# A change to a kernel

A Trainium2 kernel in Tile. Each change is traced through the code before it is run; then its result is given, and at the end why.

## The inputs

From the reference program:

~~~python
D_MODEL = 1024
BATCH = 1
SEQ = 1024
DEPTH = 2
CHUNK = 64
Q_BLOCK = 128
N_A_LAYERS = DEPTH // 2
N_B_LAYERS = DEPTH - N_A_LAYERS
HEAD_DIM = 64
FOX_HEADS = D_MODEL // HEAD_DIM
DIFF_HEADS = D_MODEL // (2 * HEAD_DIM)
DIFF_V_DIM = 2 * HEAD_DIM
D_FF = 2816
CONV_WIDTH = 3
ROPE_THETA = 10000.0
LN_EPS = 1e-5
RMS_EPS = 1e-5
DN_ALPHA = (2 * DEPTH) ** 0.25
DN_BETA = (8 * DEPTH) ** -0.25
kernel_name = 'yoco_fox_diffattn_convffn_deepnorm'
_drawn_inputs = setup_inputs
def setup_inputs(seed: int = 0) -> dict:
    key = jax.random.key(seed)
    ks = jax.random.split(key, 20)
    d = D_MODEL
    f32 = jnp.float32
    nrm = lambda k, shape, sc: jax.random.normal(k, shape, f32) * sc
    return {
        'x': jax.random.normal(ks[0], (BATCH, SEQ, d), f32),
        'a_w_in': nrm(ks[1], (N_A_LAYERS, d, 3 * d + FOX_HEADS), d ** -0.5),
        'a_b_f': jax.random.uniform(ks[2], (N_A_LAYERS, FOX_HEADS), f32, 1.0, 6.0),
        'a_w_out': nrm(ks[3], (N_A_LAYERS, d, d), DN_BETA * d ** -0.5),
        'kv_w': nrm(ks[4], (d, 2 * DIFF_HEADS * HEAD_DIM + DIFF_HEADS * DIFF_V_DIM), d ** -0.5),
        'b_w_q': nrm(ks[5], (N_B_LAYERS, d, 2 * DIFF_HEADS * HEAD_DIM), d ** -0.5),
        'b_lambda': nrm(ks[6], (N_B_LAYERS, 4, HEAD_DIM), 0.1),
        'b_subln_g': 1.0 + nrm(ks[7], (N_B_LAYERS, DIFF_V_DIM), 0.02),
        'b_w_out': nrm(ks[8], (N_B_LAYERS, DIFF_HEADS * DIFF_V_DIM, d), DN_BETA * d ** -0.5),
        'ffn_w_in': nrm(ks[9], (DEPTH, d, 2 * D_FF), d ** -0.5),
        'ffn_conv_w': nrm(ks[10], (DEPTH, CONV_WIDTH, 2 * D_FF), CONV_WIDTH ** -0.5),
        'ffn_conv_b': nrm(ks[11], (DEPTH, 2 * D_FF), 0.02),
        'ffn_w_out': nrm(ks[12], (DEPTH, D_FF, d), DN_BETA * D_FF ** -0.5),
        'ln_attn_g': 1.0 + nrm(ks[13], (DEPTH, d), 0.02),
        'ln_attn_b': nrm(ks[14], (DEPTH, d), 0.02),
        'ln_ffn_g': 1.0 + nrm(ks[15], (DEPTH, d), 0.02),
        'ln_ffn_b': nrm(ks[16], (DEPTH, d), 0.02),
    }
def setup_inputs(seed=0):
    import zlib
    import numpy as np
    out = dict(_drawn_inputs(seed))
    spreads = {}
    factors = {'b_subln_g': 8.0, 'ffn_conv_b': 5.87}
    for name, (base, spread) in spreads.items():
        noise = np.random.default_rng([zlib.crc32(name.encode()), seed]).standard_normal(out[name].shape)
        drawn = base * np.exp(spread * noise) if base else spread * noise
        out[name] = __import__('jax').numpy.asarray(drawn.astype(out[name].dtype))
    for name, factor in factors.items():
        out[name] = (out[name] * factor).astype(out[name].dtype)
    return out
~~~

## The kernel

This version passes the check below. Parts that the changes do not touch are left out, as marked.

~~~python
import math
from contextlib import ExitStack
import numpy as np
import concourse.bass as bass
from concourse import mybir
from concourse.masks import make_identity
from concourse._compat import with_exitstack
F32 = mybir.dt.float32
F32R = mybir.dt.float32r
AF = mybir.ActivationFunctionType
ALU = mybir.AluOpType
AX = mybir.AxisListType
# ... lines 13 to 16 left out
P = 128
S = 1024
D = 1024
KT = D // P
NT = S // P
HD = 64
NHA = 16
NHB = 8
FF = 2816
NH = FF // P
EPS = 1e-5
ALPHA = 4 ** 0.25
# ... lines 29 to 34 left out
        self.at = {}
    def run(self, *streams):
        live = [dict(gen=g, total=t, ahead=a, done=0.0, cond=None, first=f) for g, t, a, f in streams]
# ... lines 38 to 61 left out
    def after(self, key, lat=0.0):
        return lambda: None if key not in self.at else self.at[key] + lat
def plain(gen):
    for _ in gen:
        pass
def take(gen, n):
    for _ in range(n):
        c = next(gen, None)
        if c is None:
            return
        yield c
@with_exitstack
def trunk_kernel(ctx, tc, A):
    nc = tc.nc
    f32 = lambda ap: ap.bitcast(F32)
    def move(out, in_):
        nc.sync.dma_start(out=f32(out) if out.dtype == F32R else out, in_=f32(in_) if in_.dtype == F32R else in_)
    def pools(*names, side=None):
        st = ExitStack()
        kw = {"side": side} if side else {}
        return st, [st.enter_context(tc.tile_pool(name=n, bufs=1, reuse_waits="tile", **kw)) for n in names]
    const = ctx.enter_context(tc.tile_pool(name="const", bufs=1))
    shift = ctx.enter_context(tc.tile_pool(name="shift", bufs=1))
    nc.gpsimd.memset(shift.tile([P, 8], F32, name="shift0"), 0.0)
    right = ctx.enter_context(tc.tile_pool(name="right", bufs=1, side="right"))
    nc.gpsimd.memset(right.tile([P, 32], F32, name="shift2"), 0.0)
    wpool = ctx.enter_context(tc.tile_pool(name="wpool", bufs=3))
    shift = ctx.enter_context(tc.tile_pool(name="shift2", bufs=1))
    nc.gpsimd.memset(shift.tile([P, 8], F32, name="shift1"), 0.0)
    sm = ctx.enter_context(tc.tile_pool(name="sm", bufs=6))
    psum = ctx.enter_context(tc.tile_pool(name="psum", bufs=2, space=PSUM))
    wide = []
    def psum_phase():
        st = ExitStack()
        wide[:] = [st.enter_context(tc.tile_pool(name="psum_w", bufs=2, space=PSUM))]
        return st
    dram = ctx.enter_context(tc.tile_pool(name="dram", bufs=1, space=DRAM))
    made = wpool.tile([P, 3, P], F32, name="made", tag="raw", bufs=2)
# ... lines 100 to 118 left out
    qk_scale = const.tile([P, 1], F32, name="qk_scale")
# ... lines 120 to 123 left out
    def new_x(pool):
        for s in range(2):
            both = pool.tile([P, 2, KT, 512], F32R, name=f"x{s}", tag=f"xs{s}")
# ... lines 127 to 140 left out
    def split_w(src, eng, n=1024, into=None, first=0):
        raw = wpool.tile([P, n], F32, name="raw", tag="raw", bufs=2)
        if into is None:
            into = (wpool.tile([P, n], F32R, name="whi", tag="whi"), wpool.tile([P, n], F32R, name="wlo", tag="wlo"))
# ... lines 145 to 149 left out
    def mm3_steps(ps, pairs, every, cost, first=True, last=True, joined=False):
# ... lines 151 to 159 left out
    def mm3(ps, pairs, first=True, last=True, joined=False):
# ... lines 161 to 164 left out
    def moments(y, halves=None):
        st = sm.tile([P, 2, 6], F32, name="st", tag="st", bufs=3)
# ... lines 167 to 176 left out
    def layer_norm(y, g_bc, b_bc, out=None, spread=False, halves=None):
        mean, rs = moments(y, halves)
        if spread:
            nm = sm.tile([P, 1], F32, name="nm", tag="nm", bufs=3)
            nc.gpsimd.tensor_scalar(nm, mean, rs, -1.0, ALU.mult, ALU.mult)
            nc.scalar.activation(y, y, AF.Identity, bias=nm, scale=rs)
            nc.vector.tensor_tensor(y, y, g_bc, ALU.mult)
            nc.gpsimd.tensor_tensor(y, y, b_bc, ALU.add)
        else:
            nc.vector.scalar_tensor_tensor(y, y, mean, g_bc, ALU.subtract, ALU.mult)
            for c in (slice(0, 512), slice(512, D)) if halves else (slice(0, D),):
                nc.vector.scalar_tensor_tensor(y[:, c], y[:, c], rs, b_bc[:, c], ALU.mult, ALU.add)
                if halves and out is not None:
                    nc.sync.dma_start(out=out[:, c], in_=y[:, c])
        if out is not None and (spread or not halves):
            nc.sync.dma_start(out=out, in_=y)
    def bank(tag, name, shape=(P, 512)):
        return (wide[0] if tag == "S" else psum).tile(list(shape), F32, name=name, tag=tag, bufs=4 if tag == "S" else 2)
    def x_from(y, t, tags="TT"):
        s, o = divmod(t * P, 512)
        for g in range(2):
            ps = bank(tags[g], "tps", [P, 4, P])
            for k in range(4):
                nc.tensor.transpose(ps[:, k, :], y[:, (4 * g + k) * P:(4 * g + k + 1) * P], ident)
            hi = xh[s][:, 4 * g:4 * g + 4, o:o + P]
            lo = xl[s][:, 4 * g:4 * g + 4, o:o + P]
            nc.scalar.copy(hi, ps)
            nc.vector.tensor_tensor(lo, ps, f32(hi), ALU.subtract)
    def bc_row(dst, src):
        nc.sync.dma_start(out=dst, in_=src.partition_broadcast(P))
    class OutProj:
# ... lines 208 to 210 left out
        def start(self):
            self.ws = []
            for s in range(2):
                both = self.xp.tile([P, 2, 4, D], F32R, name=f"wo{s}", tag=f"xs{s}")
                hi, lo = both[:, 0], both[:, 1]
# ... lines 216 to 220 left out
        def of(self, t):
            return self.y[t if t < 3 else (t + 1) % 2]
        def part(self, t, k0, k1):
            n = k1 - k0
            oraw = wpool.tile([P, n, P], F32, name="oraw", tag="raw", bufs=2)
            src = self.oT_d[:, :, t * P:(t + 1) * P].rearrange("k p s -> p k s")
            cut = max(k0, min(k1, self.parts))
            for a, b in ((k0, cut), (cut, k1)):
                if a < b:
                    nc.sync.dma_start(out=oraw[:, a - k0:b - k0, :], in_=src[:, a:b, :])
            oh = wpool.tile([P, n, P], F32R, name="oh", tag="whi")
            ol = wpool.tile([P, n, P], F32R, name="ol", tag="wlo")
            round_to("act", oh, oraw)
            sub("dve", ol, oraw, f32(oh))
            if k0 == 0:
                if t == 2:
                    self.y.append(self.third())
                nc.sync.dma_start(out=self.of(t), in_=self.res[t])
            y = self.of(t)
            for h in range(2):
                ps = psum.tile([P, 512], F32, name="op", tag="D")
                c = slice(h * 512, (h + 1) * 512)
                yield from mm3_steps(ps, [(oh[:, k, :], ol[:, k, :], self.ws[k0 + k][0][:, c], self.ws[k0 + k][1][:, c])
                                          for k in range(n)], 3, 216)
                if k0 == 0:
                    nc.vector.scalar_tensor_tensor(y[:, c], y[:, c], ALPHA, ps, ALU.mult, ALU.add)
                else:
                    nc.vector.tensor_tensor(y[:, c], y[:, c], ps, ALU.add)
        def tile(self, t, k0=0):
            yield from self.part(t, k0, KT)
            layer_norm(self.of(t), self.g_bc, self.b_bc, self.x_d[t], t < NT - 1)
        def stream(self, W, T, ready, early, k0):
            yield W.after("dense")
            self.start()
            end = W.clock
            yield lambda: end + T["w"]
# ... lines 257 to 280 stand in the diff
                ps = bank(tags[g], "tps", [P, 4, P])
                for k in range(4):
# ... lines 283 to 359 stand in the diff
        def product(ps, w, x, first=False):
            mm3(ps, [(w[:, 0, k * P:(k + 1) * P], w[:, 1, k * P:(k + 1) * P], x[0][:, k, :], x[1][:, k, :])
                     for k in range(4)], first, joined=True)
        def hidden(i, ops):
            a = bank("S", "ua")
# ... lines 365 to 380 stand in the diff
                nc.scalar.copy(uv[:, 512:S], c)
            yield
# ... lines 383 to 389 stand in the diff
            yield
            product(a, ops["A22"], X["T4"])
            with urgent():
                nc.scalar.copy(uv[:, 0:512], a)
# ... lines 394 to 466 stand in the diff
        lo_, hi_ = slice(0, 512), slice(512, D)
        src = {"A11": lambda m: h_d[2 * m][:, lo_], "A12": lambda m: h_d[2 * m + 1][:, lo_],
# ... lines 469 to 484 stand in the diff
            else:
                for n, r in enumerate(rs):
                    nc.scalar.copy(o[:, n, 0:512], r)
                    nc.vector.tensor_tensor(o[:, n, 512:1024], r, f32(o[:, n, 0:512]), ALU.subtract)
            return o
        def times(ps, o, t, first, last):
            a = [o[:, 0, c + t * P:c + (t + 1) * P] for c in (0, 512)]
            b = [o[:, 1, c:c + 512] for c in (0, 512)]
            mm3(ps, [(a[0], a[1], b[0], b[1])], first=first, last=last, joined=True)
        def turn(ps, o, m, first=False):
# ... lines 495 to 507 stand in the diff
        for m in range(NM):
            turn(Cs, parted(pair(m, "A12", "B21")), m, first=True)
        for t in range(4):
            to_y(t, lo_, Cs[t], False)
        Cs = [bank(tag, "dnc") for tag in "TDTD"]
        for m in range(NM):
            r5, r6 = pair(m, "S1", "T1"), pair(m, "A11", "B22")
            nc.vector.tensor_tensor(s2[:, m], r5[:, 0], r6[:, 0], ALU.subtract)
            nc.vector.tensor_tensor(t2[:, m], r6[:, 1], r5[:, 1], ALU.subtract)
            turn(As, parted(s2[:, m], t2[:, m]), m)
            turn(Cs, parted(r5), m, first=True)
        for t in range(4):
            to_y(t, hi_, As[t], True)
        for t in range(4):
            to_y(t + 4, hi_, Cs[t], True)
        for m in range(NM):
            r = pair(m, "A22", "B11")
            nc.vector.tensor_tensor(r[:, 0], r[:, 0], s2[:, m], ALU.subtract)
            nc.vector.tensor_tensor(r[:, 1], t2[:, m], r[:, 1], ALU.subtract)
# ... lines 527 to 529 left out
        for m in range(NM):
            r = pair(m, "A22", "B21")
            nc.vector.tensor_tensor(r[:, 1], r[:, 1], t2[:, m], ALU.subtract)
            turn(As, parted(r), m)
        if layer == 0:
            new_x(xp2)
        def last(m):
            r = pair(m, "A12", "B22")
            nc.vector.tensor_tensor(r[:, 0], r[:, 0], s2[:, m], ALU.subtract)
            return parted(r)
# ... lines 540 to 557 stand in the diff
        m = mask.shape[1]
        mns = []
        for c0 in range(0, w, 512):
            k = W.at["bank"] = W.at.get("bank", -1) + 1
            if k >= 3:
                yield W.after(("free", k - 3))
            n = min(512, w - c0)
# ... lines 565 to 571 left out
            fold(out[:, c0:c0 + n], ps[:, :n], slice(c0, c0 + n), mn)
            mns.append(mn)
            cost = 0.84 * n + (0.42 * m if dg else 0)
            W.at["free", k] = W.clock + cost + T["f0"] + T["f1"] * n / P
# ... lines 576 to 578 left out
        W.at["min"] = mns[0]
    def value_streams(W, T, heads, pool, down, cost, finish, gate):
        wait = []
        def ups():
            for u in range(4 * heads):
# ... lines 584 to 586 left out
                pts = [W.at["sm", u, q][0] for q in range(2)]
                for g in range(j + 1):
# ... lines 589 to 599 left out
                    wait.append((th, tl, W.clock + 0.85 * n + T["t"]))
                    yield 0.85 * n
        def downs():
            for u in range(4 * heads):
                h, j = divmod(u, 4)
                for g in range(j + 1):
# ... lines 606 to 612 left out
                    th, tl, _ = wait.pop(0)
# ... lines 614 to 618 left out
    x1_d = [dram.tile([P, D], F32, name=f"x1d{t}") for t in range(NT)]
    x2_d = [dram.tile([P, D], F32, name=f"x2d{t}") for t in range(NT)]
    x3_d = [dram.tile([P, D], F32, name=f"x3d{t}") for t in range(NT)]
    def fox(xp, pool, top):
        oT_d = dram.tile([KT, P, S], F32, name="oTd")
        q_d = [dram.tile([HD, 2, S], F32R, name=f"qd{h}") for h in range(NHA)]
        k_d = [dram.tile([HD, 2, S], F32R, name=f"kd{h}") for h in range(NHA)]
        v_d = [dram.tile([P, 4, NT, P], F32R, name=f"vd{g}") for g in range(NHA // 4)]
        c_d = dram.tile([NHA, S], F32, name="cd")
        ring = [0]
        def p_tile(i, shape=None, name="pt"):
            return pool.tile(shape or [P, (i + 1) * P], F32, name=name, tag=f"p{i}")
        def load_x(s, k):
            ring[0] += 1
            raw = p_tile(3 + ring[0] % 5, [P, 512], "xraw")
# ... lines 634 to 639 left out
        def v_weights(g, also=None):
            n = 256 + (NHA if g == 0 else 0)
            per = 3 if g == 0 else 4
            src = A["av0"] if g == 0 else A["av"]
            wv = []
            for c in range(0, KT, per):
                m = min(per, KT - c) * n
                i = c // per if g == 0 else 2 * (g - 1) + c // per
                wv.append(split_w(src[i, :, :m], ("act", "dve") if g == 0 and c == 0 else ("gps", "gps"), m,
                                  first=n if g == 0 and c == 0 else 0))
# ... lines 650 to 659 left out
        def v_group(g, wv):
# ... lines 661 to 668 left out
            first = []
            if g == 0:
                first = [wide[0].tile([P, 512], F32, name="vp", tag="s", bufs=3) for t in range(3)]
                first.append(psum.tile([P, 512], F32, name="vp", tag="T"))
# ... lines 673 to 677 left out
            for t in range(NT):
# ... lines 679 to 684 left out
                if g == 0:
                    nc.vector.tensor_tensor(fz[:, t, :], ps[:, 256:n], bf_bc, ALU.add)
                vt = pool.tile([P, 4, 2, HD], F32R, name="vt", tag="vt", bufs=2)
                sv = ps[:, 0:256].rearrange("p (h d) -> p h d", h=4)
                nc.scalar.copy(vt[:, :, 0, :], sv)
                nc.vector.tensor_tensor(vt[:, :, 1, :], sv, f32(vt[:, :, 0, :]), ALU.subtract)
                move(out=v_d[g][:, :, t, :], in_=vt.rearrange("p h a d -> p h (a d)"))
                end = W.clock
                yield lambda end=end: end + 1000
        def gates():
            n = NT * NHA
            z = fz.rearrange("p t h -> p (t h)")
            na, u, e, r, l = (p_tile(i, [P, n], f"g{i}") for i in range(5))
            nc.vector.scalar_tensor_tensor(na, z, -1.0, z, ALU.mult, ALU.min)
            nc.scalar.activation(e, na, AF.Exp)
            nc.vector.tensor_scalar(u, e, 1.0, None, ALU.add)
            nc.scalar.activation(l, u, AF.Ln)
            nc.vector.tensor_scalar(na, u, -1.0, None, ALU.add)
            nc.vector.tensor_tensor(e, e, na, ALU.subtract)
            nc.vector.reciprocal(r, u)
            nc.vector.tensor_tensor(e, e, r, ALU.mult)
            nc.vector.tensor_tensor(l, l, e, ALU.add)
            nc.vector.tensor_scalar(z, z, 0.0, None, ALU.min)
            nc.vector.tensor_tensor(z, z, l, ALU.subtract)
            ls = p_tile(7, [NHA, S], "ls")
            for g in range(2):
                ps = psum.tile([P, 512], F32, name="gps", tag="T")
                for t in range(4):
                    nc.tensor.transpose(ps[:NHA, t * P:(t + 1) * P], fz[:, 4 * g + t, :], ident)
                nc.vector.tensor_copy(ls[:, g * 512:(g + 1) * 512], ps[:NHA, :])
            one = pool.tile([NHA, S], F32, name="one", tag="oT", bufs=2)
            nc.vector.memset(one, 1.0)
            c = pool.tile([NHA, S], F32, name="c", tag="cb", bufs=2)
# ... lines 718 to 732 stand in the diff
                yield lambda: end + TA["d"]
        oTs = {}
        W = Weave(tc, int(TA["h"]))
        def load(h):
            q2 = pool.tile([P, S], F32R, name="q2", tag="q2", bufs=2)
            ka = pool.tile([P, S], F32R, name="ka", tag="ka", bufs=2)
            kb = pool.tile([P, S], F32R, name="kb", tag="kb", bufs=2)
            move(out=q2, in_=q_d[h].rearrange("p l s -> (p l) s"))
            for n, kk in enumerate((ka, kb)):
                move(out=kk, in_=k_d[h][:, n:n + 1, :].broadcast_to([HD, 2, S]))
            vv = pool.tile([P, NT, P], F32R, name="vv", tag="vv", bufs=3)
            move(out=vv, in_=v_d[h // 4][:, h % 4, :, :])
            cbc = pool.tile([P, S], F32, name="cbc", tag="cb", bufs=2)
            bc_row(cbc, c_d[h])
            if h % 2 == 0:
                oTs[h // 2] = pool.tile([P, S], F32, name="oT", tag="oT", bufs=2)
            return q2, ka, kb, cbc, vv, oTs[h // 2]
        def fold(h):
            cbc = heads[h][3]
            def add(out, ps, c, mn):
                nc.vector.tensor_tensor_reduce(out=out, in0=ps, in1=cbc[:, c], op0=ALU.add, op1=ALU.min, scale=1.0,
                                               scalar=3e38, accum_out=mn)
            return add
        def softmax(pt, mn):
# ... lines 757 to 760 left out
            nc.gpsimd.tensor_scalar(pt, pt, rr, 1.0, ALU.mult, ALU.mult)
# ... lines 762 to 771 left out
        def finish(h, j, pv, pts):
            oT = heads[h][5]
# ... lines 774 to 790 left out
        def score_stream():
            for h in range(NHA):
                yield W.after(("load", h), TA["l"])
                q2, ka, kb, cbc, vv, oT = heads[h]
                for i in range(NT):
                    W.at["at", h, i] = W.clock
                    u = h * 4 + i // 2
                    n = h * NT + i
# ... lines 799 to 802 left out
                    W.at["sm", u, i % 2] = softmax(pt, W.at["min"])
                    W.at["smt", u, i % 2] = W.clock + TA["s0"] + TA["s1"] * (i + 1)
        def dense():
            steps = [("v", 0)]
            for h in range(NHA):
                steps.append(("qk", h))
                if h % 4 == 2 and h + 2 < NHA:
                    steps.append(("v", h // 4 + 1))
            def prep(kind, n):
                if kind == "v":
                    return v_weights(n)
                return split_w(A["aqk"][n], ("gps", "gps"))
            into = [pool.tile([P, S], F32R, name=f"w0{t}", tag=t, bufs=2) for t in ("ka", "kb")]
            w = v_weights(0, lambda: split_w(A["aqk"][0], ("act", "dve"), into=into))
            turns = v_group(0, w), qk(0, into)
            yield from take(turns[0], 8)
            yield from take(turns[1], 5)
            yield from turns[0]
            gates()
            w = prep(*steps[2])
            yield from turns[1]
            for n, (kind, i) in list(enumerate(steps))[2:]:
                nxt = prep(*steps[n + 1]) if n < len(steps) - 1 else None
# ... lines 826 to 836 stand in the diff
              (op.stream(W, TA, lambda t: W.after(("val", 60 + t // 2), 6000), W.after(("val", 8 * int(TA["k"]) - 1), 6000), int(TA["k"])), 83000.0, -2.0, False))
        return op
    v1_d = [dram.tile([P, 2, NT, 2 * P], F32R, name=f"b_v{p}") for p in range(NHB // 2)]
    def b_v_weights(p):
        return [split_w(A["bv"][2 * p + n], ("gps", "gps") if p > 1 else ("act", "dve")) for n in range(2)]
    def b_v(p, wv, clock, vpool, tiles=range(NT)):
        for t in tiles:
            ps = psum.tile([P, 256], F32, name="vp", tag="D")
            prs = []
            for k in range(KT):
                w, o = wv[k // 4], (k % 4) * 256
                prs.append((xcols(xh, k, t * P, P), xcols(xl, k, t * P, P), w[0][:, o:o + 256], w[1][:, o:o + 256]))
            yield from mm3_steps(ps, prs, 8, 109)
            vt = vpool.tile([P, 2, 2, P], F32R, name="vt", tag="vt", bufs=2)
            src = ps.rearrange("p (h d) -> p h d", h=2)
            nc.scalar.copy(vt[:, :, 0, :], src)
            nc.vector.tensor_tensor(vt[:, :, 1, :], src, f32(vt[:, :, 0, :]), ALU.subtract)
            move(out=v1_d[p][:, :, t, :], in_=vt.rearrange("p h a d -> p h (a d)"))
            end = clock()
            yield lambda end=end: end + 1000
    def diff(xp, pool, big, keep, wv0):
        oT_d = dram.tile([KT, P, S], F32, name="oT2d")
        q_d = [dram.tile([HD, 2, 2, S], F32R, name=f"b_qd{h}") for h in range(NHB)]
        k_d = [dram.tile([HD, 2, 2, S], F32R, name=f"b_kd{h}") for h in range(NHB)]
        cosT = keep.tile([P, S], F32, name="cosT", tag="cosT")
        sinT = keep.tile([P, S], F32, name="sinT", tag="sinT")
        nc.sync.dma_start(out=cosT, in_=A["cosT"])
        nc.sync.dma_start(out=sinT, in_=A["sinT"])
        lp = big.tile([P, 4 * HD], F32, name="lp", tag="p7")
        bc_row(lp, A["lam"])
        lr = const.tile([P, 2], F32, name="lr")
        lj = big.tile([P, HD], F32, name="lj", tag="p6")
        for m in range(2):
            nc.vector.tensor_tensor_reduce(out=lj, in0=lp[:, 2 * m * HD:(2 * m + 1) * HD],
# ... lines 871 to 879 left out
        def b_qk(h, is_q, w):
            c = -0.125 if is_q else 1.0
            for s in range(2):
                cs = slice(s * 512, (s + 1) * 512)
                hl = keep.tile([P, 2, 512], F32R, name="hl", tag="hl")
                ps = psum.tile([P, 512], F32, name="pj", tag="D")
                yield from mm3_steps(ps, x_half(w, s), 6, 216)
                t2 = keep.tile([P, 2, 512], F32, name="rt", tag="rt")
# ... lines 888 to 1019 left out
        def dense():
            clock = lambda: W.clock
            steps = [("v", 0)]
            for h in range(NHB):
                steps += [("k", h), ("q", h)]
                if h % 2 == 1 and h + 1 < NHB:
                    steps.append(("v", h // 2 + 1))
            def prep(kind, n):
                if kind == "v":
                    return b_v_weights(n)
                return split_w(A["b" + kind][n], ("act", "dve") if n == 0 else ("gps", "gps"))
            w = wv0
            for n, (kind, i) in enumerate(steps):
                nxt = prep(*steps[n + 1]) if n < len(steps) - 1 else None
                if kind == "v":
                    yield from b_v(i, w, clock, pool, range(0, NT if n else 4))
                else:
                    yield from b_qk(i, kind == "q", w)
                w = nxt
            W.at["dense"] = W.clock
        W = Weave(tc, int(TB["h"]))
        op = OutProj(xp, A["bwo"], oT_d, KT, x2_d, x3_d, [], lambda: big.tile([P, S], F32, name="y2", tag="ka", bufs=3), None, None, 4)
        def finish():
            op.y = [keep.tile([P, D], F32, name=f"yw{n}", tag=t) for n, t in enumerate(("hl", "rt"))]
            op.g_bc = keep.tile([P, D], F32, name="g_bc", tag="cosT")
            op.b_bc = keep.tile([P, D], F32, name="b_bc", tag="sinT")
# ... lines 1046 to 1050 left out
              (ups, NHB * 3920.0, TB["v"], True), (downs, NHB * 5900.0, TB["v"], True), (out_stream(), 32 * 218.0, 0.0, True),
              (finish(), 83000.0, -2.0, False))
        return op
    st_xa, (xp,) = pools("x_a", side="right")
    st_top, (top,) = pools("att_a2", side="right")
    st_a, (pool,) = pools("att_a")
    st_p = psum_phase()
    op = fox(xp, pool, top)
# ... lines 1059 to 1077 stand in the diff
        st, (f,) = pools("down_a", side="right")
        open_f.append(st)
        return x, f
    pend = []
    wv0 = []
    def tail_a(t, y, f):
        if t >= 4:
            x_from(y, t, "SS")
            if t == 6:
# ... lines 1087 to 1098 stand in the diff
    st_k, (keep,) = pools("b_keep")
    st_l, (pool,) = pools("att_b2")
    st_r, (big,) = pools("att_b1", side="right")
    st_p.close()
    st_p = psum_phase()
    op = diff(xp, pool, big, keep, wv0)
    st_p.close()
# ... lines 1106 to 1129 stand in the diff
def _layout(i):
    def cols(w, n):
        k, m = w.shape
        return w.reshape(k // P, P, m // n, n).transpose(2, 1, 0, 3).reshape(m // n, P, (k // P) * n)
    def vcols(w):
        return w.reshape(2, 4, P, -1, 256).transpose(3, 0, 2, 1, 4).reshape(-1, P, 1024)
    def pair(a, b):
        k = a.shape[0]
        return np.stack([a.reshape(k, -1, HD), b.reshape(k, -1, HD)], 2).reshape(k, -1)
    def halves(w):
        k = w.shape[0]
        return w.reshape(k, 2, NHB, 2, HD // 2).transpose(0, 2, 3, 1, 4).reshape(k, -1)
    aw, kv, bq = i["a_w_in"][0], i["kv_w"], i["b_w_q"][0]
    lg, lb, fg, fb = i["ln_attn_g"], i["ln_attn_b"], i["ln_ffn_g"], i["ln_ffn_b"]
    w0 = np.concatenate([aw[:, 2 * D:2 * D + 256], aw[:, 3 * D:]], 1).reshape(KT, P, -1)
    w0 = np.concatenate([w0, np.zeros_like(w0[:1])])
    av0 = w0.reshape(3, 3, P, -1).transpose(0, 2, 1, 3).reshape(3, P, -1)
    inv = (1.0 / (np.float32(10000.0) ** (np.arange(0, HD, 2, dtype=np.float32) / np.float32(HD)))).astype(np.float32)
    ang = np.arange(S, dtype=np.float32)[None, :] * inv[:, None]
    cos, sin = np.cos(ang), np.sin(ang)
    out = {
        "xT": i["x"][0].T.reshape(KT, P, S).transpose(1, 0, 2),
        "x": i["x"][0],
        "aqk": cols(pair(aw[:, 0:D], aw[:, D:2 * D]), P),
        "av0": av0,
        "av": vcols(aw[:, 2 * D + 256:3 * D]),
        "b_f": i["a_b_f"][0],
        "awo": i["a_w_out"][0].reshape(KT, P, D),
        "bk": cols(halves(kv[:, 0:1024]), P),
        "bq": cols(halves(bq), P),
# ... lines 1160 to 1186 left out
~~~

## The check

Each version is built for the chip and then run in the instruction-level simulator with its race detector on. The run must end, and the outputs must be finite and agree with the reference within bounds. A version can fail by a data race, a semaphore race, a deadlock, NaN or inf, wrong values, a read of memory that it has not written, or a refusal by the build. The simulator fills memory that was never written with NaN and refuses most reads of bytes that still belong to an earlier tile. Tile gives a tile its slot at its first write; tiles of one tag take their slots in the order in which the code first writes them, while other ready work may be reordered; a deadlock over slots is found when the kernel is built.

## Change 1, to the kernel above

~~~diff
--- before.py
+++ after.py
@@ -257,24 +257,22 @@
             for t in range(int(T["e"])):
                 yield early
                 yield from self.part(t, 0, k0)
-            for t in range(NT - 2):
+            for t in range(NT // 2):
                 yield ready(t)
                 yield from self.tile(t, k0 if t < T["e"] else 0)
     h_d = [dram.tile([P, S], F32, name=f"hd{i}") for i in range(NH)]
     s1_d = [dram.tile([P, 512], F32, name=f"s1d{m}") for m in range(NH // 2)]
     t1_d = [dram.tile([P, 512], F32, name=f"t1d{m}") for m in range(NH // 2)]
     xr_d = [dram.tile([P, 3, 512], F32, name=f"xrd{p}") for p in range(3)]
-    def ffn(layer, op, xp, tmp, rest, then, out, tail):
+    def ffn(layer, op, old, four, xp, tmp, then, out, tail):
         urgent = lambda: tc.high_priority(offset=400)
         B1 = [xp.tile([P, 2, 4, 512], F32R, name=f"b1{n}") for n in "hl"]
         T12 = [xp.tile([P, 2, 4, 512], F32R, name=f"t12{n}") for n in "hl"]
         X = {"B11": [b[:, 0] for b in B1], "B21": [b[:, 1] for b in B1],
              "T1": [b[:, 0] for b in T12], "T2": [b[:, 1] for b in T12]}
-        lows = {}
-        def load_y(t):
-            y = tmp.tile([P, D], F32, name="yl", tag="yl", bufs=3)
-            nc.sync.dma_start(out=y, in_=op.x_d[t])
-            return y
+        lows, kept = {}, {}
+        def small(name, shape, tag, bufs=1, dtype=F32):
+            return tmp.tile(shape, dtype, name=name, tag=tag, bufs=bufs)
         def turned(y, tags):
             out = []
             for g in range(2):
@@ -283,77 +281,89 @@
                     nc.tensor.transpose(ps[:, k, :], y[:, (4 * g + k) * P:(4 * g + k + 1) * P], ident)
                 out.append(ps)
             return out
-        def x_lo(p, y, tags="TT"):
+        def x_lo(p):
+            y = small("yl", [P, D], "tg", 2)
+            nc.sync.dma_start(out=y, in_=op.x_d[p])
             cs = slice(p * P, (p + 1) * P)
-            lows[p] = turned(y, tags)
+            lows[p] = turned(y, "TT")
             for g, ps in enumerate(lows[p]):
                 nc.scalar.copy(B1[0][:, g, :, cs], ps)
                 nc.vector.tensor_tensor(B1[1][:, g, :, cs], ps, f32(B1[0][:, g, :, cs]), ALU.subtract)
-        def late(p, r, b22):
+        def x_hi(p):
             cs = slice(p * P, (p + 1) * P)
-            for h, src in (("T34", r), ("B22", b22)):
-                hi, lo = (w[..., cs] for w in X[h])
-                nc.scalar.copy(hi, src)
-                nc.vector.tensor_tensor(lo, src, f32(hi), ALU.subtract)
-        def x_hi(p, second, bounce):
-            cs = slice(p * P, (p + 1) * P)
-            (b11, b21), (b12, b22) = lows.pop(p), second
-            r, q = ((tmp if bounce else fp).tile([P, 2, 4, P], F32, name="xr", tag=tag, bufs=1 if bounce else 2)
-                    for tag in (("xr", "xq") if bounce else ("ug", "uv")))
+            (b11, b21), (b12, b22) = lows.pop(p), turned(op.of(p + 4), "SS")
+            r = small("xr", [P, 2, 4, P], "tv")
+            q = [small("xq", [P, 4, P], "sr", 2) for _ in range(2)]
             nc.scalar.copy(r[:, 0], b12)
-            nc.vector.tensor_tensor(q[:, 0], b22, r[:, 0], ALU.subtract)
+            nc.vector.tensor_tensor(q[0], b22, r[:, 0], ALU.subtract)
             nc.vector.tensor_tensor(r[:, 0], r[:, 0], b11, ALU.subtract)
             nc.vector.tensor_tensor(r[:, 1], b22, r[:, 0], ALU.subtract)
-            nc.vector.tensor_tensor(q[:, 1], b21, r[:, 1], ALU.subtract)
+            nc.vector.tensor_tensor(q[1], b21, r[:, 1], ALU.subtract)
             nc.scalar.copy(T12[0][..., cs], r)
             nc.vector.tensor_tensor(T12[1][..., cs], r, f32(T12[0][..., cs]), ALU.subtract)
-            if bounce:
-                keep = tmp.tile([P, 512], F32, name="xb", tag="xb")
-                nc.scalar.copy(keep, b22.rearrange("p k s -> p (k s)"))
-                nc.sync.dma_start(out=xr_d[p][:, 0:2, :], in_=q.rearrange("p a k s -> p a (k s)"))
-                nc.sync.dma_start(out=xr_d[p][:, 2, :], in_=keep)
-            else:
-                late(p, q, b22)
-        y = [load_y(t) for t in (0, 4, 1)]
-        plain(op.tile(NT - 2))
-        x_lo(0, y[0])
-        x_hi(0, turned(y[1], "SS"), True)
-        steps = op.tile(NT - 1)
-        plain(take(steps, 8))
-        x_lo(1, y[2])
-        y = [load_y(t) for t in (5, 2, 3)]
-        x_hi(1, turned(y[0], "SS"), True)
-        plain(steps)
-        x_lo(2, y[1])
-        x_hi(2, turned(op.of(NT - 2), "SS"), True)
-        x_lo(3, y[2], "SS")
+            if p == 3:
+                kept[p] = q, b22
+                return
+            if p == 0:
+                kept["xb"] = small("xb", [P, 2, 4, P], "t1")
+            b = small("xb2", [P, 4, P], "raw1") if p == 2 else kept["xb"][:, p]
+            nc.scalar.copy(b, b22)
+            for h in range(2):
+                nc.sync.dma_start(out=xr_d[p][:, h, :], in_=q[h].rearrange("p k s -> p (k s)"))
+            kept[p] = None, b
+        def parts_of(dst, p, src):
+            hi, lo = (w[..., p * P:(p + 1) * P] for w in dst)
+            nc.scalar.copy(hi, src)
+            nc.vector.tensor_tensor(lo, src, f32(hi), ALU.subtract)
+        def late_t(p):
+            q = kept[p][0]
+            if q:
+                for h in range(2):
+                    parts_of([t[:, h] for t in T34], p, q[h])
+                return
+            q = small("xq2", [P, 2, 4, P], "tg", 2)
+            nc.sync.dma_start(out=q.rearrange("p a k s -> p a (k s)"), in_=xr_d[p][:, 0:2, :])
+            parts_of(T34, p, q)
+        ring = {"raw": 0, "ws": 0}
+        def raw_tile():
+            n = ring["raw"] % 4
+            ring["raw"] += 1
+            if n < 2:
+                return wpool.tile([P, D], F32, name="raw", tag="raw", bufs=2)
+            return small("raw2", [P, D], f"raw{n - 2}")
+        raws = {}
+        def load_w(i, halves=(0, 1)):
+            for half in halves:
+                raws[i, half] = raw_tile()
+                nc.sync.dma_start(out=raws[i, half], in_=A["w1"][layer, i + half * NH])
         def w_parts(i):
-            raw = [wpool.tile([P, D], F32, name="raw", tag="raw", bufs=2) for half in range(2)]
-            for half in range(2):
-                nc.sync.dma_start(out=raw[half], in_=A["w1"][layer, i + half * NH])
-            a11, a12, a21, a22 = (r[:, c:c + 512] for r in raw for c in (0, 512))
+            cut = lambda half: [raws[i, half][:, c:c + 512] for c in (0, 512)]
             ops = {}
             def split(name, src, tag):
-                w = (fp if tag == "ws" else wpool).tile([P, 2, 512], F32R, name=tag, tag=tag, bufs=4 if tag == "ws" else 3)
+                if tag == "ws":
+                    w = ws[ring["ws"] % 3]
+                    ring["ws"] += 1
+                else:
+                    w = wpool.tile([P, 2, 512], F32R, name=tag, tag=tag, bufs=3)
                 nc.scalar.copy(w[:, 0], src)
                 nc.vector.tensor_tensor(w[:, 1], src, f32(w[:, 0]), ALU.subtract)
                 ops[name] = w
             def both(name, a, b, op):
-                r = fp.tile([P, 512], F32, name="sr", tag="sr", bufs=3)
+                r = small("sr", [P, 512], "sr", 2)
                 nc.vector.tensor_tensor(r, a, b, op)
                 return r
+            a11, a12 = cut(0)
             split("A11", a11, "whi")
             split("A12", a12, "wlo")
             yield ops
+            a21, a22 = cut(1)
             s1 = both("S1", a21, a22, ALU.add)
             s2 = both("S2", s1, a11, ALU.subtract)
             split("S2", s2, "ws")
-            yield ops
             split("S1", s1, "ws")
             yield ops
+            split("S4", both("S4", a12, s2, ALU.subtract), "whi")
             split("S3", both("S3", a11, a21, ALU.subtract), "ws")
-            yield ops
-            split("S4", both("S4", a12, s2, ALU.subtract), "whi")
             yield ops
             split("A22", a22, "wlo")
             yield ops
@@ -365,16 +375,15 @@
             product(a, ops["A11"], X["B11"], first=True)
             b = bank("D", "ub")
             product(b, ops["A12"], X["B21"], first=True)
-            yield
-            ug = fp.tile([P, S], F32, name="ug", tag="ug", bufs=2)
-            uv = fp.tile([P, S], F32, name="uv", tag="uv", bufs=2)
+            ug = four[0].tile([P, S], F32, name="ug", tag=four[1][i % 2])
+            uv = four[0].tile([P, S], F32, name="uv", tag=four[1][2 + i % 2])
             with urgent():
                 nc.scalar.copy(ug[:, 0:512], a)
                 nc.vector.tensor_tensor(ug[:, 0:512], ug[:, 0:512], b, ALU.add)
+            yield
             product(a, ops["S2"], X["T2"])
             with urgent():
                 nc.scalar.copy(ug[:, 512:S], a)
-            yield
             c = bank("S", "uc")
             product(c, ops["S1"], X["T1"], first=True)
             with urgent():
@@ -383,7 +392,6 @@
             product(a, ops["S3"], X["T3"])
             with urgent():
                 nc.vector.tensor_tensor(uv[:, 512:S], uv[:, 512:S], a, ALU.add)
-            yield
             product(c, ops["S4"], X["B22"])
             with urgent():
                 nc.vector.tensor_tensor(ug[:, 512:S], ug[:, 512:S], c, ALU.add)
@@ -394,73 +402,98 @@
             ts = []
             for half, u in enumerate((ug, uv)):
                 k = i + half * NH
-                t = fp.tile([P, S], F32, name="tv" if half else "tg", tag="tv" if half else "tg", bufs=2 if half else 3)
+                t = small("tv" if half else "tg", [P, S], "tv" if half else "tg", 1 if half else 2)
                 nc.scalar.activation(t, u, AF.Identity, bias=cb[:, k:k + 1], scale=cw[:, 2, k:k + 1])
                 for j in (1, 2):
                     nc.vector.scalar_tensor_tensor(t[:, j:], u[:, :S - j], cw[:, 2 - j, k:k + 1], t[:, j:],
                                                    ALU.mult, ALU.add)
                 ts.append(t)
             nc.scalar.activation(ts[0], ts[0], AF.Silu)
-            nc.vector.tensor_tensor(ts[0], ts[0], ts[1], ALU.mult)
-            nc.sync.dma_start(out=h_d[i], in_=ts[0])
-            made.append(ts[0])
-            if i % 2:
-                s1, m = made.pop(0), i // 2
-                nc.gpsimd.tensor_tensor(s1[:, 512:S], s1[:, 512:S], made.pop(0)[:, 512:S], ALU.add)
-                nc.sync.dma_start(out=s1_d[m], in_=s1[:, 512:S])
-                w = wpool.tile([P, D], F32, name="raw", tag="raw", bufs=2)
-                nc.sync.dma_start(out=w, in_=A["w2"][layer, 2 * m])
-                nc.gpsimd.tensor_tensor(w[:, 512:D], w[:, 512:D], w[:, 0:512], ALU.subtract)
-                nc.sync.dma_start(out=t1_d[m], in_=w[:, 512:D])
+            m = i // 2
+            if i % 2 == 0:
+                for c, dst in ((slice(0, 512), ts[0][:, 0:512]), (slice(512, S), he)):
+                    nc.vector.tensor_tensor(dst, ts[0][:, c], ts[1][:, c], ALU.mult)
+                    nc.sync.dma_start(out=h_d[i][:, c], in_=dst)
+                w = small("t1", [P, 2, 512], "t1")
+                nc.sync.dma_start(out=w.rearrange("p a n -> p (a n)"), in_=A["w2"][layer, i])
+                nc.gpsimd.tensor_tensor(w[:, 1], w[:, 1], w[:, 0], ALU.subtract)
+                nc.sync.dma_start(out=t1_d[m], in_=w[:, 1])
+            else:
+                nc.vector.tensor_tensor(ts[0], ts[0], ts[1], ALU.mult)
+                nc.sync.dma_start(out=h_d[i], in_=ts[0])
+                nc.gpsimd.tensor_tensor(he, he, ts[0][:, 512:S], ALU.add)
+                nc.sync.dma_start(out=s1_d[m], in_=he)
             yield
-        made = []
+        def mixed(t, at, also):
+            steps = op.tile(t)
+            plain(take(steps, at))
+            also()
+            plain(steps)
+        mixed(4, 8, lambda: x_lo(0))
+        mixed(5, 8, lambda: (x_lo(1), x_hi(0)))
+        mixed(6, 8, lambda: (x_lo(2), x_hi(1)))
+        mixed(7, 8, lambda: (x_lo(3), x_hi(2)))
+        load_w(0)
+        load_w(1, (0,))
+        T34 = old.tile([P, 2, 2, 4, 512], F32R, name="t34", tag="xs0")
+        T34 = [T34[:, 0], T34[:, 1]]
+        room = old.tile([P, 8192], F32R, name="late", tag="xs1")
+        B22 = [room[:, n * 2048:(n + 1) * 2048].rearrange("p (k s) -> p k s", k=4) for n in range(2)]
+        ws = [room[:, 4160 + n * 1024:4160 + (n + 1) * 1024].rearrange("p (a s) -> p a s", a=2) for n in range(3)]
+        he = f32(room[:, 7232:7744])
+        cw = f32(room[:, 7744:7744 + 6 * NH]).rearrange("p (j n) -> p j n", j=3)
+        cb = f32(room[:, 7744 + 6 * NH:7744 + 8 * NH])
+        X |= {"B22": B22, "T34": T34, "T3": [b[:, 0] for b in T34], "T4": [b[:, 1] for b in T34]}
         parts = [w_parts(0), w_parts(1)]
         todo = [hidden(i, next(g)) for i, g in enumerate(parts)]
         for g in todo:
             next(g)
-        y7 = turned(op.of(NT - 1), "TT")
-        fp = rest()
-        B22 = [fp.tile([P, 4, 512], F32R, name=f"b22{n}") for n in "hl"]
-        T34 = [fp.tile([P, 2, 4, 512], F32R, name=f"t34{n}") for n in "hl"]
-        X |= {"B22": B22, "T34": T34, "T3": [b[:, 0] for b in T34], "T4": [b[:, 1] for b in T34]}
-        for n in (8, 64):
-            nc.gpsimd.memset(fp.tile([P, n], F32, name=f"shift{n}"), 0.0)
-        cw = fp.tile([P, 3, 2 * NH], F32, name="cw")
-        cb = fp.tile([P, 2 * NH], F32, name="cb")
         nc.sync.dma_start(out=cw, in_=A["cw"][layer])
         nc.sync.dma_start(out=cb, in_=A["cb"][layer])
-        x_hi(3, y7, False)
+        next(parts[0])
+        x_hi(3)
+        load_w(1, (1,))
+        next(parts[1])
+        late_t(3)
+        parts_of(B22, 3, kept[3][1])
         for p in range(3):
-            r = fp.tile([P, 2, 4, P], F32, name="xr2", tag="ug", bufs=2)
-            b22 = fp.tile([P, 4, P], F32, name="xb2", tag="sr", bufs=3)
-            nc.sync.dma_start(out=r.rearrange("p a k s -> p a (k s)"), in_=xr_d[p][:, 0:2, :])
-            nc.sync.dma_start(out=b22.rearrange("p k s -> p (k s)"), in_=xr_d[p][:, 2, :])
-            late(p, r, b22)
-        plain(parts[0])
+            late_t(p)
+        for g in todo:
+            next(g)
+        for p in range(3):
+            parts_of(B22, p, kept[p][1])
+        load_w(2)
         for i in range(NH):
             g = todo[i]
-            if i >= 2:
-                next(g)
-            nxt = parts[i + 1] if i + 1 < len(parts) else None
-            if nxt is None and i + 1 < NH:
-                parts.append(w_parts(i + 1))
-                nxt = parts[-1]
-                todo.append(hidden(i + 1, next(nxt)))
-            for _ in range(6):
+            if i + 2 < NH and i:
+                load_w(i + 2)
+            nxt = None
+            if i + 1 < NH:
+                if i + 1 == len(parts):
+                    parts.append(w_parts(i + 1))
+                    todo.append(hidden(i + 1, next(parts[-1])))
+                nxt = parts[i + 1]
+            if i < 2:
+                plain(parts[i])
+            for _ in range(5):
                 if next(g, 0) == 0:
                     break
-                if nxt:
+                if nxt and i:
                     next(nxt, None)
-            if nxt:
+            if nxt and i:
                 plain(nxt)
         xp2, fp = then()
+        ops = []
+        def rooms():
+            ops.extend(fp.tile([P, 2, 1088], F32R, name=f"opj{n}", tag=f"opj{n}") for n in range(7))
+        if layer:
+            rooms()
         Y = [fp.tile([P, D], F32, name=f"y{t}") for t in range(NT)]
-        for t in range(NT):
-            nc.sync.dma_start(out=Y[t], in_=op.x_d[t])
         g_bc = fp.tile([P, D], F32, name="g_bc")
         b_bc = fp.tile([P, D], F32, name="b_bc")
-        bc_row(g_bc, A["lnp"][4 * layer + 2])
-        bc_row(b_bc, A["lnp"][4 * layer + 3])
+        if not layer:
+            vt = [fp.tile([P, 2, 2, P], F32R, name="vt", tag="vt", bufs=2) for _ in range(2)]
+            rooms()
         NM = NH // 2
         s2 = xp2.tile([P, NM, 512], F32, name="s2", tag="xs0")
         t2 = xp2.tile([P, NM, 512], F32, name="t2", tag="xs1")
@@ -469,16 +502,18 @@
                "A22": lambda m: h_d[2 * m + 1][:, hi_], "S1": lambda m: s1_d[m], "T1": lambda m: t1_d[m],
                "B11": lambda m: A["w2"][layer, 2 * m][:, lo_], "B21": lambda m: A["w2"][layer, 2 * m + 1][:, lo_],
                "B22": lambda m: A["w2"][layer, 2 * m + 1][:, hi_]}
-        ring = [0]
+        ring = {"pr": 0, "opj": 0}
         def pair(m, a, b):
-            tag = ("raw", "whi", "wlo", "whi", "wlo", "raw", "whi", "wlo")[ring[0] % 8]
-            ring[0] += 1
+            tag = ("raw", "raw", "whi", "wlo", "whi", "wlo", "whi", "wlo")[ring["pr"] % 8]
+            ring["pr"] += 1
             r = wpool.tile([P, 2, 512], F32, name="pr", tag=tag, bufs=2 if tag == "raw" else 3)
             nc.sync.dma_start(out=r[:, 0], in_=src[a](m))
             nc.sync.dma_start(out=r[:, 1], in_=src[b](m))
             return r
         def parted(*rs):
-            o = fp.tile([P, 2, 1088], F32R, name="opj", tag="opj", bufs=7)
+            n = 6 - ring["opj"] % 7
+            o = ops[n] if ring["opj"] < 7 else fp.tile([P, 2, 1088], F32R, name="opj", tag=f"opj{n}")
+            ring["opj"] += 1
             if len(rs) == 1:
                 nc.scalar.copy(o[:, :, 0:512], rs[0])
                 nc.vector.tensor_tensor(o[:, :, 512:1024], rs[0], f32(o[:, :, 0:512]), ALU.subtract)
@@ -495,13 +530,19 @@
             for t in range(4):
                 times(ps[t], o, t, first and m == 0, m == NM - 1)
         def to_y(t, c, ps, first):
-            if first:
-                nc.vector.scalar_tensor_tensor(Y[t][:, c], Y[t][:, c], ALPHA, ps, ALU.mult, ALU.add)
-            else:
-                nc.vector.tensor_tensor(Y[t][:, c], Y[t][:, c], ps, ALU.add)
+            with urgent():
+                if first:
+                    nc.vector.scalar_tensor_tensor(Y[t][:, c], Y[t][:, c], ALPHA, ps, ALU.mult, ALU.add)
+                else:
+                    nc.vector.tensor_tensor(Y[t][:, c], Y[t][:, c], ps, ALU.add)
         As = [bank("S", "dna") for t in range(4)]
         for m in range(NM):
             turn(As, parted(pair(m, "A11", "B11")), m, first=True)
+            if m == 3:
+                for t in range(NT):
+                    nc.sync.dma_start(out=Y[t], in_=op.x_d[t])
+                bc_row(g_bc, A["lnp"][4 * layer + 2])
+                bc_row(b_bc, A["lnp"][4 * layer + 3])
         for t in range(4):
             to_y(t, lo_, As[t], True)
         Cs = [bank(tag, "dnc") for tag in "TDTD"]
@@ -540,18 +581,18 @@
         for t in range(4):
             to_y(t + 4, lo_, As[t], True)
             layer_norm(Y[t + 4], g_bc, b_bc, out(t + 4))
-        for m in range(NM - 4):
+        for m in range(NM - 6):
             turn(Cs, last(m), m)
-            if m >= 2 and m < 6:
-                tail(m + 2, Y[m + 2], fp)
-        os = [last(m) for m in range(NM - 4, NM)]
+            if m:
+                tail(m + 3, Y[m + 3], fp)
+        os = [last(m) for m in range(NM - 6, NM)]
         for t in range(4):
             for m, o in enumerate(os):
-                times(Cs[t], o, t, False, m == 3)
+                times(Cs[t], o, t, False, m == 5)
             def add(h, t=t):
                 if h:
                     to_y(t, hi_, Cs[t], False)
-            layer_norm(Y[t], g_bc, b_bc, out(t), t < 3, add)
+            layer_norm(Y[t], g_bc, b_bc, out(t), t < 3 and layer == 1, add)
             tail(t, Y[t], fp)
     def score_tile(W, T, i, q, ka, kb, mask, out, fold):
         w = (i + 1) * P
@@ -718,15 +759,15 @@
             nc.vector.tensor_tensor_scan(out=c, data0=one, data1=ls, initial=0.0, op0=ALU.mult, op1=ALU.add)
             nc.sync.dma_start(out=c_d, in_=c)
         def qk(h, w):
-            hl = top.tile([P, 2, S], F32R, name="hl", tag="hl")
             for s in range(2):
                 cs = slice(s * 512, (s + 1) * 512)
+                hl = top.tile([P, 2, 512], F32R, name="hl", tag=f"hl{s}")
                 ps = psum.tile([P, 512], F32, name="pj", tag="D")
                 yield from mm3_steps(ps, x_half(w, s), 6, 216)
-                nc.scalar.mul(hl[:, 0, cs], ps, qk_scale)
-                nc.vector.scalar_tensor_tensor(hl[:, 1, cs], ps, qk_scale, f32(hl[:, 0, cs]), ALU.mult, ALU.subtract)
-                move(out=q_d[h][:, :, cs], in_=hl[0:HD, :, cs])
-                move(out=k_d[h][:, :, cs], in_=hl[HD:P, :, cs])
+                nc.scalar.mul(hl[:, 0], ps, qk_scale)
+                nc.vector.scalar_tensor_tensor(hl[:, 1], ps, qk_scale, f32(hl[:, 0]), ALU.mult, ALU.subtract)
+                move(out=q_d[h][:, :, cs], in_=hl[0:HD])
+                move(out=k_d[h][:, :, cs], in_=hl[HD:P])
                 end = W.clock
                 if s == 1:
                     W.at["qk", h] = end
@@ -826,11 +867,11 @@
                 yield from (v_group if kind == "v" else qk)(i, w)
                 w = nxt
             W.at["dense"] = W.clock
-        y = top.tile([P, 2, D], F32, name="yw", tag="hl")
+        y = [top.tile([P, D], F32, name=f"yw{n}", tag=f"hl{n}") for n in range(2)]
         op = OutProj(xp, A["awo"], oT_d, KT - 1, [A["x"][t * P:(t + 1) * P, :] for t in range(NT)],
-                     x1_d, [y[:, 0, :], y[:, 1, :]],
-                     lambda: pool.tile([P, S], F32, name="y2", tag="oT", bufs=2), top.tile([P, D], F32, name="g_bc"),
-                     top.tile([P, D], F32, name="b_bc"), 0)
+                     x1_d, y,
+                     lambda: pool.tile([P, S], F32, name="y2", tag="oT", bufs=2),
+                     top.tile([P, D], F32, name="g_bc", tag="g"), top.tile([P, D], F32, name="b_bc", tag="b"), 0)
         ups, downs = value_streams(W, TA, NHA, pool, down, 436, finish, lambda u: None)
         W.run((load_stream(), 1.0, 9.0, False), (dense(), 250000.0, TA["a"], False), (score_stream(), NHA * 4360.0, TA["c"], True),
               (ups, NHA * 3920.0, TA["v"], True), (downs, NHA * 3920.0, TA["v"], True),
@@ -1059,19 +1100,14 @@
     st_p.close()
     st_p = psum_phase()
     st_a.close()
-    st_xb, (xp,) = pools("x_b")
+    st_xb, (xp2,) = pools("x_b")
     st_t, (tmp,) = pools("tmp_b")
     open_f, open_x = [], []
-    def rest_a():
+    def then_a():
+        st_t.close()
+        st_xb.close()
         st_top.close()
         st_xa.close()
-        st_t.close()
-        st, (f,) = pools("ffn_a", side="right")
-        open_f.append(st)
-        return f
-    def then_a():
-        open_f.pop().close()
-        st_xb.close()
         st, (x,) = pools("x_b2")
         open_f.append(st)
         open_x.append(x)
@@ -1087,12 +1123,11 @@
                 wv0.extend(b_v_weights(0))
             return
         pend.append((y, t))
-        if t:
-            x_from(*pend.pop(0), "TD")
         if t == 3:
             plain(b_v(0, wv0, lambda: 0.0, f, range(4, NT)))
-            x_from(*pend.pop(0), "TD")
-    ffn(0, op, xp, tmp, rest_a, then_a, lambda t: x2_d[t], tail_a)
+            for p in pend:
+                x_from(*p, "SS")
+    ffn(0, op, xp, (top, ("hl1", "hl0", "g", "b")), xp2, tmp, then_a, lambda t: x2_d[t], tail_a)
     open_f.pop().close()
     st_xb = open_f.pop()
     xp = open_x.pop()
@@ -1106,24 +1141,20 @@
     st_p = psum_phase()
     st_l.close()
     st_r.close()
-    st_xc, (xp,) = pools("x_c", side="right")
+    st_xc, (xp2,) = pools("x_c", side="right")
     st_t, (tmp,) = pools("tmp_c", side="right")
-    def rest_b():
+    def then_b():
+        st_t.close()
+        st_xc.close()
         st_k.close()
         st_xb.close()
-        st_t.close()
-        st, (f,) = pools("ffn_b")
-        open_f.append(st)
-        return f
-    def then_b():
-        open_f.pop().close()
-        st_xc.close()
         st, (x,) = pools("x_c2", side="right")
         open_f.append(st)
         st, (f,) = pools("down_b")
         open_f.append(st)
         return x, f
-    ffn(1, op, xp, tmp, rest_b, then_b, lambda t: A["out"][t * P:(t + 1) * P, :], lambda t, y, f: None)
+    ffn(1, op, xp, (keep, ("rt", "hl", "cosT", "sinT")), xp2, tmp, then_b, lambda t: A["out"][t * P:(t + 1) * P, :],
+        lambda t, y, f: None)
     open_f.pop().close()
     open_f.pop().close()
     st_p.close()
~~~

### Trace

1. Hunks in order.
- `OutProj.stream` now does tiles 0 to 3 (`NT // 2`).
- `ffn` takes `old, four, xp, tmp`. Its `small` tiles use tags `tg` (2), `tv` (1), `sr` (2), `t1`, `raw0`, `raw1`.
- `x_hi` puts r in `tv` and q in two `sr` tiles. For p = 3 it keeps q and b22 in `kept`; otherwise it sends q to `xr_d`.
- `load_w` and `raw_tile` rotate four raw tiles.
- `w_parts` merges S2 and S1 into one section and moves S4 before S3. Its `ws` operands are three fixed views of `room`, and its `sr` drops from 3 buffers to 2.
- `hidden` has its yields moved, and ug/uv come from `four`.
- The even/odd tail uses `he`. Tiles 4 to 7 go through `mixed`.
- T34 and room take tags xs0 and xs1 of `old`. The start-up order is rewritten.
- The down phase gets seven `opj` tags, a later Y load, NM - 6, and a new tail order.
- `qk` splits hl into hl0 and hl1. The pool closings are rewritten.

2. `stream` with `range(NT // 2)` does t = 0..3. `mixed(4..7)` does the other four through `op.tile(t)`, so each tile is done once. For layer 0, `T["e"]` comes from unseen lines. `op.tile(t)` starts at k0 = 0, and an early part would exist only for t < e. This closes if e is at most 4, which the printed lines do not show.

3. Buffers of `op.of`: t = 4 gives y[1], 5 gives y[0], 6 gives y[1], 7 gives y[0]. `x_hi(0)` reads `op.of(4)` inside `mixed(5)` after 8 steps. Tile 6 overwrites y[1], traced after that read, so the write waits. `x_hi(3)` reads `op.of(7)`, which is y[0] and is last written by tile 7. For layer 0, ug takes tags hl1 and hl0 of `top`. hidden(0) takes hl1 (`yw1`) and hidden(1) takes hl0 (`yw0`), whose last reader is the turn in `x_hi(3)`. hidden(1)'s ug therefore waits for that turn, which needs two S banks. hidden(0) and hidden(1) each hold one S bank as `a`, and S has 4 buffers, so two remain. Closed for PSUM.

4. Room arithmetic: B22 covers 0 to 4096. ws starts at 4160 and three views of 1024 end at 7232. he ends at 7744. cw and cb take 8 * 22 = 176, ending at 7920, below 8192. No overlap.

5. Raw tiles: `load_w(0)` uses n = 0, 1 (wpool), and `load_w(1, (0,))` uses n = 2, tag `raw0`. `load_w(1, (1,))` uses n = 3, tag `raw1`. `xb2` for p = 2 also lives in `raw1`, and its last read is `parts_of(B22, 2, ...)`, traced later than `next(parts[1])`. Is that a cycle? That copy needs xb2 and the room view only, with no new slot from a shared tag, so it may be scheduled ahead and free `raw1`. No cycle from this alone.

6. `sr`, two slots, at start-up. First writes in code order are needed. For p = 0, 1, 2 the q tiles are freed by their DMAs to `xr_d`. Then:
- The first `next` of each `w_parts` stops after A12 and makes no `sr` tile.
- `next(parts[0])` runs `s1 = both(...)`, `s2 = both(...)`, splits S2 and S1, and yields. Tiles: s1(0), s2(0).
- `x_hi(3)`: q0, q1.
- `next(parts[1])`: s1(1), s2(1).
- In the loop, `plain(parts[0])` at i = 0 runs `both("S4", a12, s2, ...)`: S4(0), then S3(0).

7. Lifetimes: s1(0) is freed after S2 and the S1 split. s2(0) is still read by S4(0), so it holds its slot until that instruction. That leaves one slot for everything between.

8. Question: does q1 already stop? q0 takes s1(0)'s slot. q1 needs another, and s2(0) holds it. `late_t(3)` reads q0 in `parts_of([t[:, h] for t in T34], p, q[h])`, and for h = 0 that needs q0 alone plus T34. T34's slot xs0 is free once tile 7's matmuls have read the weights. If the scheduler brings that forward, q0 is freed and q1 follows. So q1 need not be the block; this stage can pass with reordering.

9. Next, s1(1) takes the slot after q1's parts are made. Now the slots hold s2(0) and s1(1). `s2 = both("S2", s1, a11, ...)` for i = 1 reads s1(1) and writes a new `sr` tile, so s1(1) cannot be freed before s2(1) has a slot. s2(0) cannot be freed before S4(0) runs. S4(0) itself writes an `sr` tile first, and its first write comes after s2(1)'s in code order. Thus s2(1) waits for S4(0), and S4(0) waits for s2(1). Even apart from that order, S4(0) would find both slots taken.

10. Can another reader release s2(0)? Its readers are the S2 split (two instructions) and S4's subtract. The last is reached only through `parts[0]`'s third `next`. Before the loop, `parts[0]` is advanced twice in all: once in the `todo` comprehension and once by `next(parts[0])`. The loop's `if i < 2: plain(parts[i])` is the first place that reaches S4. The cycle stands on every schedule that keeps the first-write order of the tag.

11. A second fault at the same place: `w = ws[ring["ws"] % 3]`. parts[0] writes S2 to ws[0] and S1 to ws[1]; parts[1] writes S2 to ws[2] and S1 to ws[0]. The product `product(a, ops["S2"], X["T2"])` of hidden(0) is traced later, in the second `for g in todo: next(g)`. It would therefore read i = 1's S1 in ws[0]. These are views of one tile, so Tile orders the accesses in code order and the value is simply wrong. This is finite and met only if the program could be built and run.

12. Steady state for comparison: for i ≥ 2 the generator makes s1, s2, S4, S3 in a row. S4 takes s1's slot while s2 is live, and S3 follows after s2 or S4 is freed. Two slots suffice there, so the stop belongs to the start-up interleaving only.

13. Remaining places, briefly. `parted` uses ops in the order 6..0 and then new tiles of the same tags, so each tag is one buffer reused after its readers. Y is loaded at m == 3, before the first `to_y`. `NM - 6` = 5 turns, m = 0..4, with tails 4..7 for m = 1..4, then six os out of seven `opj` slots, finishing with `m == 5`. The counts agree. `qk`'s `hl[0:HD]` and `hl[HD:P]` have shape [64, 2, 512], matching `q_d[h][:, :, cs]`.

14. Weighing: the slot cycle on `sr` (s2(0) held for S4(0), s1(1) held for s2(1), S4(0) behind s2(1)) is expected to be found while the kernel is built. That comes ahead of the overwritten ws[0], which would give wrong values at run time. The forecast is a deadlock over slots.

Verdict before the run: it deadlocks (chance of passing: 3 in 100).

### Result

The version deadlocked.

~~~text
DeadlockException: Deadlock detected!
Tile raw2_7806 (needed by I-7807, InstDMACopy from kernel.py::338) is waiting for a slot of tag 'raw0' of pool 'tmp_b' (bufs=1); all of that tag's slots are held by raw2_7540.
Tile raw_7734 (needed by I-7735, InstDMACopy from kernel.py::338) is waiting for a slot of tag 'raw' (without tag= or offset=, a tile's tag is its name) of pool 'wpool' (bufs=2); all of that tag's slots are held by raw_7536, raw_7538.
Tile raw2_7808 (needed by I-7809, InstDMACopy from kernel.py::338) is waiting for a slot of tag 'raw1' of pool 'tmp_b' (bufs=1); all of that tag's slots are held by raw2_7646.
Tile sr_7650 (needed by I-7651, InstTensorTensor from kernel.py::353) is waiting for a slot of tag 'sr' (without tag= or offset=, a tile's tag is its name) of pool 'tmp_b' (bufs=2); all of that tag's slots are held by sr_7620, sr_7648.
If the tiles on a line above must be live at the same time, raise bufs= for their tag or give some of them another tag.
  line 1214, in kernel: with _tile.TileContext(nc, schedule_with_timeline_sim=True) as tc:
~~~

## Trying a fix

Steps 6 to 10 found it: `sr_7620` is s2(0), `sr_7648` s1(1), `sr_7650` s2(1). Step 11's `ws` overwrite needs mending too, and recurs for i >= 2: the loop writes the next S2 and S1 before `product(a, ops["S2"], X["T2"])`. The repair must finish and consume first.

~~~diff
--- before.py
+++ after.py
@@ -451,7 +451,8 @@
         nc.sync.dma_start(out=cw, in_=A["cw"][layer])
         nc.sync.dma_start(out=cb, in_=A["cb"][layer])
-        next(parts[0])
+        plain(parts[0])
         x_hi(3)
         load_w(1, (1,))
+        next(todo[0])
         next(parts[1])
         late_t(3)
@@ -459,6 +460,5 @@
         for p in range(3):
             late_t(p)
-        for g in todo:
-            next(g)
+        next(todo[1])
         for p in range(3):
             parts_of(B22, p, kept[p][1])
@@ -466,4 +466,6 @@
         for i in range(NH):
             g = todo[i]
+            if i >= 2:
+                next(g)
             if i + 2 < NH and i:
                 load_w(i + 2)
~~~

S4(0) now follows s2(0) directly in `sr`, so neither q nor s1(1) comes between them. `whi` and `wlo` keep their order within three slots. The c bank of hidden(0) can take b12's slot in S, and c of hidden(1) the slot of b22. Each `ws` view is now read before its rewrite, at start-up and in the loop. The risk is a fault in the down phase, which the build had not reached; passing is somewhat likelier than not. Chance of passing: 70 in 100.

The patched version was refused by the build.

~~~text
DOES NOT COMPILE: [INTERNAL_ERROR] [NCC_INLA001] Unhandled exception with message: === BIR verification failed ===
Reason: Instruction output is consumed by FP32r matmult I-7660 but is not rounded to FP32r
Instruction: I-7616
Opcode: DMACopy
Instruction Source: (DMACopy: I-7616)Source Kernel "kernel:"File "kernel.py",line 451
Output index: 0
Argument AP:
Access Pattern: [[8192,128],[1,132]]
Offset: 7744
Memory Location: {late_7543}@SB<0,196448>(128x32768)#Internal DebugInfo: <late_7543||[128, 8192]>
[cut]
~~~

### A second try, on top of the first

The slot deadlock is gone; a fault that it hid shows. The compiler refuses I-7616, a DMA of 132 elements at offset 7744 of `late_7543`. That is `cw` (6 * 22 = 132), a view of `room`, set by `cw = f32(room[:, 7744:7744 + 6 * NH])`. The source is the plain float32 `A["cw"]`. The FP32r matmul I-7660 is not shown, but likely reads `ws` or `B22`, which end by 7232. The ranges do not overlap, so the check likely goes by the whole tile; `cb` and `he` then make the same slip. The repair must put all three in a float32 tile, 512 + 176 = 688 columns. One `wlo` slot holds 1024, so no pool grows. A22 leaves `wlo` for a fourth `ws` view: 4096 + 4 * 1024 = 8192. Only A12 still rotates there.

~~~diff
--- before.py
+++ after.py
@@ -342,5 +342,5 @@
             def split(name, src, tag):
                 if tag == "ws":
-                    w = ws[ring["ws"] % 3]
+                    w = ws[ring["ws"] % 4]
                     ring["ws"] += 1
                 else:
@@ -366,5 +366,5 @@
             split("S3", both("S3", a11, a21, ALU.subtract), "ws")
             yield ops
-            split("A22", a22, "wlo")
+            split("A22", a22, "ws")
             yield ops
         def product(ps, w, x, first=False):
@@ -440,8 +440,9 @@
         room = old.tile([P, 8192], F32R, name="late", tag="xs1")
         B22 = [room[:, n * 2048:(n + 1) * 2048].rearrange("p (k s) -> p k s", k=4) for n in range(2)]
-        ws = [room[:, 4160 + n * 1024:4160 + (n + 1) * 1024].rearrange("p (a s) -> p a s", a=2) for n in range(3)]
-        he = f32(room[:, 7232:7744])
-        cw = f32(room[:, 7744:7744 + 6 * NH]).rearrange("p (j n) -> p j n", j=3)
-        cb = f32(room[:, 7744 + 6 * NH:7744 + 8 * NH])
+        ws = [room[:, 4096 + n * 1024:4096 + (n + 1) * 1024].rearrange("p (a s) -> p a s", a=2) for n in range(4)]
+        misc = wpool.tile([P, D], F32, name="misc", tag="wlo", bufs=3)
+        he = misc[:, 0:512]
+        cw = misc[:, 512:512 + 6 * NH].rearrange("p (j n) -> p j n", j=3)
+        cb = misc[:, 512 + 6 * NH:512 + 8 * NH]
         X |= {"B22": B22, "T34": T34, "T3": [b[:, 0] for b in T34], "T4": [b[:, 1] for b in T34]}
         parts = [w_parts(0), w_parts(1)]
~~~

Every write left in `room` comes from `split` or `parts_of` and has F32R outputs, so the refusal should go. The two free `wlo` slots hold A12 of two neighbours, and A12(i) is read before A12(i + 1) is written. In `ws` the order S2, S1, S3, A22 gives each name one view, rewritten only after its product. The risk is a third fault: no run has yet reached values or races. Passing stays likelier than not. Chance of passing: 77 in 100.

The patched version passed the check.

The run confirms that the two patches together pass; it was not made on a chip. No run tested a hunk alone, so no run shows that `he` had to move, or that the loop gives wrong values without its early `next(g)`; the second follows from the code. The patch cures the faults. It gives up `room` for `he`, `cw`, `cb` and one rotating `wlo` slot. "A12(i) is read before A12(i + 1) is written" is false at start-up: A12(1) is written first, in its own slot.

## Why change 1 failed

The rule that decides the deadlock is the slot rule of the check: tiles of one tag are first written in code order, and a slot stays held until its tile's last reader has run. Before the change `sr` had three slots, and `plain(parts[0])` ran before parts[1] made any `sr` tile.

A view of a fixed tile has no slot to wait for. Tile orders the accesses in code order, so a value rewritten before its reader is lost without an error. Before the change, `ws` had four slots of its own, and the loop advanced hidden(i) first.

The refusal shows a third rule, as its message puts it for this DMA from the kernel input `A["cw"]`: an output that an FP32r matmul consumes must be rounded to FP32r. The passing run fits a check by whole tile. Before the change `cw` and `cb` were float32 tiles of their own.

On a chip. The build stops while the instructions are being ordered, so no program exists and nothing reaches a chip.

The trace in hindsight. Steps 9 and 10 decided it, and they hold. Step 8's doubt is settled: the message shows `sr` held by no `xq` tile, so q0 and q1 did pass. Step 5's is settled too, since `raw1` is held by `raw2_7646`, not by `xb2`. Step 2 rested on the unseen `T["e"]`.

The overwrite of step 11 stands in the code, though no run showed its wrong values. The patched version calls `next(todo[0])` before parts[1] writes S2 and S1.

Step 12 holds for `sr`, but the steady state was not followed for `ws`, where hidden(i) lost its early `next(g)`. Step 4 holds as arithmetic; it did not ask which dtype is written into the tile.

To carry over. When a change cuts a tag's slots or interleaves generators that share it, write its first writes in code order and the last reader of each tile; look for a holder whose last reader must itself take a later slot of that tag, or waits for something that does. Where slots become views of one tile, follow each view to its reader as well, and check the dtype of every write into that tile.
